# A change to a kernel

A Trainium2 kernel in raw Bass. Each change is traced through the code before it is run; then its result is given, and at the end why.

## The inputs

From the reference program:

~~~python
D_MODEL = 1024
BATCH = 1
SEQ = 512
DEPTH = 2
HEAD_DIM = 64
N_HEADS = D_MODEL // HEAD_DIM
N_MIXERS = 4
GROUP_HEADS = N_HEADS // N_MIXERS
GROUP_WIDTH = GROUP_HEADS * HEAD_DIM
D_FF = 4 * D_MODEL
NORM_EPS = 1e-6
Q_BLOCK = 128
NEG_INF = -1e30
FORCE = 1e30
TINY = 1e-30
N_BUCKETS = 32
MAX_DISTANCE = 128
N_BIAS_HEADS = 3 * GROUP_HEADS
MOBA_BLOCK = 256
MOBA_TOPK = 3
MOBA_Q_CHUNK = 64
NSA_KV_DIM = HEAD_DIM
CMP_LEN = 32
CMP_STRIDE = 16
CMP_HIDDEN = 256
SLC_LEN = 64
SLC_TOPN = 4
WINDOW = 512
DIFF_HALF = HEAD_DIM // 2
SPLIT_SIZES = ((GROUP_WIDTH,) * 3
               + (GROUP_WIDTH,) * 3
               + (GROUP_WIDTH,)
               + (NSA_KV_DIM,) * 6
               + (3 * GROUP_HEADS,)
               + (GROUP_WIDTH,) * 3)
D_IN = sum(SPLIT_SIZES)
D_FF_2 = 2816
D_POOL = 256
POOL_WINDOWS = (2, 4, 8, 16)
POOL_GROUP = D_POOL // len(POOL_WINDOWS)
D_CONV = 256
CONV_WIDTH = 3
NA_HEADS = 8
NA_HEAD_DIM = 64
D_NA = NA_HEADS * NA_HEAD_DIM
def setup_inputs(seed=0):
    out = dict(first_inputs(seed))
    for name, value in second_inputs(seed + 1).items():
        if name != "x":
            out[name + "_2"] = value
    return out
def setup_inputs(seed=0):
    import zlib
    import numpy as np
    out = dict(_drawn_inputs(seed))
    spreads = {}
    factors = {'cmp_pos_k': 23.094,
     'cmp_pos_v': 3.044,
     'diff_lambda': 15.2,
     'pool_scale_2': 3.249,
     'rpb_2': 64.0}
    for name, (base, spread) in spreads.items():
        noise = np.random.default_rng([zlib.crc32(name.encode()), seed]).standard_normal(out[name].shape)
        drawn = base * np.exp(spread * noise) if base else spread * noise
        out[name] = jnp.asarray(drawn.astype(out[name].dtype))
    for name, factor in factors.items():
        out[name] = (out[name] * factor).astype(out[name].dtype)
    return out
~~~

## The kernel

This version passes the check below. Parts that the changes do not touch are left out, as marked.

~~~python
import math
from collections import namedtuple
from contextlib import ExitStack
import numpy as np
import concourse.bass as bass
from concourse import mybir
ALU = mybir.AluOpType
ACT = mybir.ActivationFunctionType
AX = mybir.AxisListType
F32 = mybir.dt.float32
F32R = mybir.dt.float32r
P = 128
# ... lines 13 to 16 left out
NC = D_MODEL // P
HEAD = 64
HEADS = 4
# ... lines 20 to 28 left out
CMP_LEN, CMP_STRIDE, CMP_HIDDEN = 32, 16, 256
# ... lines 30 to 33 left out
DIFF_HALF = HEAD // 2
ALPHA = (2.0 * DEPTH) ** 0.25
POOL_WINDOWS = (2, 4, 8, 16)
GRID_W = 64
GRID_H = SEQ // GRID_W
# ... lines 39 to 44 left out
NA_TILES = ((0, 2), (0, 3), (1, 3), (2, 2))
NA_KEYS = [n * P for _, n in NA_TILES]
NA_RUNS = ((1, 0, 3), (2, 3, 4), (2, 1, 3), (0, 0, 2), (3, 2, 4))
NA_REACH = 3 * NA_COLS
NA_EDGE = 2 * NA_COLS
NA_BIAS = GRID_H * (NA_REACH + 2 * NA_EDGE)
assert GRID_W == NT * NA_COLS and NA_COLS * GRID_H == P
# ... lines 52 to 54 left out
assert sum(PARTS2) * P == D_FF2
SLOTS = 4
BLOCKS_AT = 12 * SEQ
PIECE = NC * P
R_ATT, R_OUT = 8, NC // SLOTS
R_UP, R_DOWN = PART // SLOTS, NC // SLOTS
ROUND_OUT = R_ATT
ROUND_MLP = ROUND_OUT + R_OUT
R_PART1 = R_UP + R_DOWN
ROUNDS1 = ROUND_MLP + PARTS1 * R_PART1
# ... lines 65 to 71 left out
ROUND_B2 = DEPTH * ROUNDS1
# ... lines 73 to 97 left out
NA_AT = {name: n for n, name in enumerate(NA_ORDER)}
assert len(NA_ORDER) == NA_PIECES
STATS = 8
GATE_LOW = 32
A_ORDER = ("c s w g p0 p1 C0 C1 v0 C2 C3 q0 C4 C5 k0 C6 C7 v1 "
           "q1 k1 v2 q2 k2 v3 q3 k3 v4 q4 k4 v5 q5 k5").split()
A_AT = {name: n for n, name in enumerate(A_ORDER)}
A_BANK = {name: n for n, name in enumerate(name for name in A_ORDER if name[0] != "C")}
assert len(A_ORDER) == R_ATT * SLOTS
STREAM = A_ORDER[A_AT["k2"]:]
# ... lines 108 to 112 left out
N_UNITS = len(UNITS)
N_STEPS = N_UNITS + 3
STAGES_A = 8
FIRST = [min(u for u, x in enumerate(UNITS) if x.stage == stage) for stage in range(STAGES_A)]
LAST = [max(u for u, x in enumerate(UNITS) if x.stage == stage) for stage in range(STAGES_A)]
CHUNK = [4, 5, 0, 1, 6, 7, 2, 3]
def group_of(u):
    return UNITS[u].stage, UNITS[u].part if UNITS[u].kind == "nsa" else 0
GROUP_START = [max(v for v in range(u + 1) if v == 0 or group_of(v - 1) != group_of(v)) for u in range(N_UNITS)]
ENDS_GROUP = [u == N_UNITS - 1 or group_of(u) != group_of(u + 1) for u in range(N_UNITS)]
TURNED = 13 * P
STICKS = range(FIRST[2], LAST[3] + 1)
RING = 4
def ring_slot(u):
    if u < STICKS.start:
        return u % RING
    if u in STICKS:
        return 1 + (u - STICKS.start) % (RING - 1)
    return (0, 3, 1, 2)[(u - STICKS.stop) % RING]
# ... lines 132 to 150 stand in the diff
    for name, w in widths.items():
        out[name] = (at, at + w)
        at += w
    return out, at
CONST, CONST_W = columns(ident=P, ones=P, neg_rows=12, head_ones=P, strict=SEQ, cover=N_SLC, past=NT * N_SLC,
                         force=NT * N_SLC, earlier=N_SLC * N_SLC, inv_count=2 * SEQ, mask_inner=NA_REACH, mask_first=NA_EDGE, mask_last=NA_EDGE)
PAR1, PAR1_W = columns(norm_attn=NC, norm_mlp=NC, final_norm=NC, pos=CMP_LEN, subln=1, lam_init=2,
                       lam=4 * DIFF_HALF, w2k=2 * HEAD, w2v=2 * HEAD)
PAR2, PAR2_W = columns(ln_g=3 * NC, ln_b=3 * NC, pool_scale=2, conv=6, pool_w=2 * HEAD)
def emit(nc, x_in, weights, const_in, bucket_in, par1_in, par2_in, table_in, rpb_in, out):
    with ExitStack() as ctx:
        def sb(name, shape, dtype=F32):
            return ctx.enter_context(nc.sbuf_tensor(name, shape, dtype))
        def sem(name):
            return ctx.enter_context(nc.semaphore(name))
# ... lines 166 to 208 left out
        def cut(n):
            place[0] += n
            assert place[0] <= 32 * SEQ
# ... lines 212 to 215 left out
        assert place[0] == BLOCKS_AT
# ... lines 217 to 226 left out
        assert raw_at + raw_size == place[0]
        rpb_raw = big[:, raw_at:raw_at + raw_size].rearrange("p (h r k) -> p h r k", h=NA_HEADS, r=GRID_H)
        pair_bias = cut(2 * NA_BIAS).rearrange("p (h k) -> p h k", h=2)
        cuts = (0, GRID_H * NA_REACH, GRID_H * (NA_REACH + NA_EDGE), NA_BIAS)
        inner_bias, first_bias, last_bias = (
            pair_bias[:, :, a:b].rearrange("p h (r k) -> p h r k", r=GRID_H) for a, b in zip(cuts, cuts[1:]))
        pcT = cut(SEQ)
        assert place[0] <= 32 * SEQ
        turned = [a[:, 0:TURNED].rearrange("p (b s) -> p b s", s=P) for a in (turned0, turned1)]
        def turned_tile(hh, t, first, n):
            at = 3 * first + t
            return turned[hh][:, at:at + 3 * (n - 1) + 1:3, :]
        def turned_row(hh, key, first, last):
            return turned[hh][:, 3 * key + first:3 * key + last, :].rearrange("p b s -> p (b s)")
# ... lines 241 to 270 left out
        def bit(n):
            place2[0] += n
            assert place2[0] <= 1024
# ... lines 274 to 280 left out
        rank = bit(NT * N_SLC).rearrange("p (t j) -> p t j", t=NT)
        sel_neg = bit(NT * N_SLC).rearrange("p (t j) -> p t j", t=NT)
        cmax, csum = bit(NT * HEADS), bit(NT * HEADS)
        eps_norm, eps_ln, one_col = bit(1), bit(1), bit(1)
        lam_prod = bit(2 * DIFF_HALF)
        gx = bit(4 * CMP_PAD).rearrange("p (g n) -> p g n", g=4)
        gt = bit(4 * CMP_PAD).rearrange("p (g n) -> p g n", g=4)
        h1v = sb("h1v", [P, 2, HEADS, CMP_PAD])
        vc_diag = sb("vc_diag", [P, GROUP])
        beats = score[:, 0, :].rearrange("p (b n) -> p b n", b=2)
        share = sb("share", [P, P], F32R)
        tab33 = sb("tab33", [N_BUCKETS + 1, 12])
        def bank(name):
            return ctx.enter_context(nc.psum_tensor(name, [P, SEQ], F32))
        acc = [bank("acc0"), bank("acc1")]
        scp = [bank("score0"), bank("score1")]
# ... lines 297 to 303 stand in the diff
        x_loaded = [sem(f"x_loaded{t}") for t in range(NT)]
        par_loaded, rpb_loaded = sem("par_loaded"), sem("rpb_loaded")
        split_done, high_done = sem("split_done"), sem("high_done")
        op_raw, op_hi, op_lo = sem("op_raw"), sem("op_hi"), sem("op_lo")
        last_squared, next_rounded = sem("last_squared"), sem("next_rounded")
        centre_summed, centre_ready, centre_out, first_centred = (
            sem("centre_summed"), sem("centre_ready"), sem("centre_out"), sem("first_centred"))
        squares_added, ln_total, mean_squared, var_ready = (
            sem("squares_added"), sem("ln_total"), sem("mean_squared"), sem("var_ready"))
        hid_ready, relu_ready = sem("hid_ready"), sem("relu_ready")
        bias_stored = [sem(f"bias_stored{n}") for n in range(3)]
        rows_stored, t5_loaded, stored = sem("rows_stored"), sem("t5_loaded"), sem("stored")
        pe_end, act_end, dve_end, pool_end = sem("pe_end"), sem("act_end"), sem("dve_end"), sem("pool_end")
        x_turned, vec_ready, vec_copied, tab_set = (sem("x_turned"), sem("vec_ready"), sem("vec_copied"),
                                                            sem("tab_set"))
        scaled_hi, scaled_lo, out_done = sem("scaled_hi"), sem("scaled_lo"), sem("out_done")
# ... lines 320 to 327 left out
        bias_loaded = [None if a is None else sem(f"bias_loaded{n}") for n, a in enumerate(stage_bias)]
# ... lines 329 to 372 left out
        def _(sp):
            first = CONST["neg_rows"][1]
            sp.dma_start(const[:, 0:first], const_in[:, 0:first]).then_inc(const_loaded, 16)
            def piece(offset, width, slot, split):
                if split is not None:
                    sp.wait_ge(split_done, split)
                sp.dma_start(wraw[:, slot, 0:width], bass.AP(weights.tensor, offset, [[width, P], [1, width]])
                             ).then_inc(w_loaded[slot], 16)
            size = P * PIECE
            for t in range(NT):
                if t < SLOTS - 1:
                    piece(t * size, PIECE, t, None)
                sp.dma_start(big[:, t * D_MODEL:(t + 1) * D_MODEL], x_in[t * P:(t + 1) * P, :]).then_inc(x_loaded[t], 16)
            piece((SLOTS - 1) * size, PIECE, SLOTS - 1, None)
            sp.dma_start(const[:, first:], const_in[:, first:]).then_inc(const_rest, 16)
# ... lines 388 to 392 left out
            for n in range(SLOTS, 6 * SLOTS):
                piece(n * size, PIECE, n % SLOTS, n - SLOTS + 1)
# ... lines 395 to 397 left out
                elif n >= 2 * SLOTS and n % 2 == 0:
                    spread(later[(n - 2 * SLOTS) // 2], 1)
            with sp.Fori(6, DEPTH * ROUNDS1) as r:
                for s in range(SLOTS):
                    piece(r * (SLOTS * size) + s * size, PIECE, s, r * SLOTS + s - SLOTS + 1)
# ... lines 403 to 407 left out
            with sp.Fori(0, DEPTH) as layer:
                at, rounds = DEPTH * ROUNDS1 * SLOTS * size, ROUND_B2
                for k, w in runs:
                    with sp.Fori(0, k) as r:
                        for s in range(SLOTS):
                            piece(layer * layer_size + r * (SLOTS * P * w) + (at + s * P * w), w, s,
# ... lines 414 to 416 left out
            for s in range(SLOTS - 1):
                last = DEPTH * (ROUNDS1 * SLOTS * size + layer_size)
                piece(last + s * size, PIECE, s, (ROUND_B2 + DEPTH * ROUNDS2 - 1) * SLOTS + s + 1)
            for half, t, copied in [(0, t, (out_copied[0], t + 1)) for t in range(NT)] + [
# ... lines 421 to 423 left out
                cols = slice(half * SEQ, (half + 1) * SEQ)
# ... lines 425 to 427 left out
        def _(pe):
            def product(slot, rnd, accum, n=NC, hi=opH, lo=opL, ready=None):
                pe.wait_ge(split_done, rnd * SLOTS + slot + 1)
                for k in range(n):
                    if ready is not None:
                        pe.wait_ge(*ready(k))
                    w = slice(k * P, (k + 1) * P)
# ... lines 435 to 437 left out
                mm.then_inc(pieces_done, 1)
            def group(j, rnd, gp, n=NC, hi=opH, lo=opL, ready=None):
                pe.wait_ge(evacuated[j % 2], gp + j // 2)
                product(j, rnd, acc[j % 2], n, hi, lo, ready)
            def four(rnd, gp, n=NC, hi=opH, lo=opL, ready=None):
                for j in range(SLOTS):
                    group(j, rnd, gp, n, hi, lo, ready if j == 0 else None)
# ... lines 445 to 448 left out
            def first_groups(n, rnd, gp, banks, folded=None):
# ... lines 450 to 452 left out
                for k in range(NC):
                    pe.wait_ge(op_hi, n * NC + (k + 1))
                    w = slice(k * P, (k + 1) * P)
                    for j, bank in enumerate(banks):
# ... lines 457 to 459 left out
                for j, bank in enumerate(banks):
# ... lines 461 to 464 left out
                    mm.then_inc(pieces_done, 1)
            def centred_group(d, rounds, gp, n, hi, lo, m):
# ... lines 467 to 469 left out
                for k in range(n):
                    w = slice(k * P, (k + 1) * P)
# ... lines 472 to 481 left out
                pe.matmul(accum, share[:, :], centre[:, :], start=False, stop=True).then_inc(pieces_done, 1)
            def keep_warm(rnd, count):
                pe.wait_ge(split_done, rnd * SLOTS + 1)
                for _ in range(count):
# ... lines 486 to 504 left out
            def rest_of(fill):
                for _ in fill:
                    pass
            def half_of(a, hh):
                return a[HEAD * hh:HEAD * (hh + 1)]
            def q_tile(hh, t, q=qT):
                return half_of(q, hh)[:, t * P:(t + 1) * P]
            def v_head(hh, v=v_nat):
                return lambda j: v[:, j, HEAD * hh:HEAD * (hh + 1)]
            def three(accum, slot, w, k, first, last, hi=opH, lo=opL):
                pe.matmul(accum, wH[:, slot, w], hi[:, k, :], start=first, stop=False)
                pe.matmul(accum, wH[:, slot, w], lo[:, k, :], start=False, stop=False)
                return pe.matmul(accum, wL[:, slot, w], hi[:, k, :], start=False, stop=last)
            def attention(layer):
                at = layer * MAPS1
                done, gp = layer * (ROUNDS1 * SLOTS), layer * GPS1 + GP_SETUP
                def open_piece(name):
                    m = A_BANK[name]
# ... lines 523 to 539 stand in the diff
                def turn_values(core):
                    pe.wait_ge(v_ready, layer * 6 + (core + 1))
                    if core > 0:
                        pe.wait_ge(v_copied, layer * 6 + core)
                    for t in range(NT):
                        mm = pe.transpose(spare[:, t * P:(t + 1) * P], vT[:, t * P:(t + 1) * P], ident)
                    mm.then_inc(v_turned, 1)
                per = PIECE // CMP_HIDDEN
                def compress(n):
                    slot = A_AT[f"C{n}"] % SLOTS
                    pe.wait_ge(split_done, done + (A_AT[f"C{n}"] + 1))
                    for k in range(per):
                        l = n * per + k
                        w = slice(k * CMP_HIDDEN, (k + 1) * CMP_HIDDEN)
                        to = scp[0][:, 0:CMP_HIDDEN]
                        pe.matmul(to, blk[:, l, :], wH[:, slot, w], start=l == 0, stop=False)
                        mm = pe.matmul(to, blk[:, l, :], wL[:, slot, w], start=False, stop=l == CMP_LEN - 1)
                    mm.then_inc(pieces_done, 1)
                pe.wait_ge(gate_folded, layer + 1)
                first_groups(layer * SPLITS1, layer * ROUNDS1, gp, acc + trp, A_AT["g"])
                rest_of(pieces(("p0", "p1")))
# ... lines 561 to 566 left out
                for t in range(NT):
                    for first in (0, GATE_LOW):
                        mm = pe.matmul(outp[:, t * P:t * P + 3 * HEADS], side[:, 3, t * P:(t + 1) * P],
                                       ident[:, first:first + 3 * HEADS], start=first == 0, stop=first > 0)
                mm.then_inc(ns_turned, 1)
                pe.wait_ge(blocks_ready, layer + 1)
                for name in A_ORDER[A_AT["C0"]:A_AT["q1"]]:
                    if name[0] == "C":
                        compress(int(name[1]))
                    else:
                        rest_of(piece(name))
                    if name == "k0":
                        turn_values(0)
                fill = pieces(("q1", "k1", "v2", "q2"))
                next(fill)
# ... lines 582 to 587 left out
                for _ in range(3):
                    next(fill)
# ... lines 590 to 599 left out
                for _ in range(3):
                    next(fill)
# ... lines 602 to 610 left out
                for _ in range(3):
                    next(fill)
                for n, src, to in ((0, pc, trp[1]), (1, pcg, trp[0])):
# ... lines 614 to 618 left out
                    if n == 0:
                        next(fill)
# ... lines 621 to 625 left out
                rest_of(fill)
                def scores(u):
# ... lines 628 to 635 left out
                    for b in range(2):
                        if u >= 1:
                            pe.wait_ge(biased, at + (2 * u + b - 1))
                        if x.kind == "nsa":
                            q, k, rows_of = side[:, 4 + x.pair, :], side[:, 1 + x.part, :], slice(HEAD * b, HEAD * (b + 1))
                        else:
                            q, k, _ = cores[x.stage - 2]
                            first = HEAD * x.part + DIFF_HALF * b if x.kind == "diff" else HEAD * b
                            rows_of = slice(first, first + (DIFF_HALF if x.kind == "diff" else HEAD))
# ... lines 645 to 678 left out
                                v = cores[x.stage - 2][2][:, j, HEAD * hh:HEAD * (hh + 1)]
                            mm = pe.matmul(half_of(outp, hh)[:, j * P:SEQ], v, turned_row(hh, j, j, NT),
                                           start=opens and j == 0, stop=closes and j == NT - 1)
                            if j == NT - 1:
                                mm.then_inc(pv_done, u + 1 - start)
                def out_group(d, order, first_block, first_piece, m):
                    pe.wait_ge(evacuated[m % 2], gp + m // 2)
                    for n, k in enumerate(order):
                        block = first_block + n
                        index = R_ATT * SLOTS + first_piece + block // NC
                        if block % NC == 0 or n == 0:
                            pe.wait_ge(split_done, done + (index + 1))
                        if d == 0:
                            pe.wait_ge(mix_lo, layer * NC + (MIX_ORDER.index(k) + 1))
                        w = slice(block % NC * P, (block % NC + 1) * P)
# ... lines 694 to 721 stand in the diff
                        if i == PIECE_STEP.get(f"v{core}", -2) + 2:
                            turn_values(core)
                    for pair in range(PAIRS):
                        if i == LAST[4 + pair] + 5:
                            pe.wait_ge(v_copied, layer * 6 + 6)
                            pe.wait_ge(df_sq, layer * PAIRS + pair + 1)
                            pe.matmul(spare[:, :], c("head_ones"), rows[:, 0, :], start=True, stop=True
                                      ).then_inc(df_sum, 1)
                rest_of(fill)
                rest_of(outs)
                for d in range(NC):
                    rest_of(out_group(d, MIX_ORDER[OUT_A:], d * OUT_B, OUT_A, 24 + NC + d))
                finish(pe, pe_end)
            def na_piece(layer, n):
                pe.wait_ge(evacuated[n % 2], layer * GPS2 + (GP_B2 + GP_NA + n // 2))
                pe.wait_ge(split_done, layer * (ROUNDS2 * SLOTS) + ((ROUND_B2 + ROUND_NA) * SLOTS + n + 1))
                slot, accum = n % SLOTS, acc[n % 2][:, :]
                for k in range(NC):
                    w = slice(k * P, (k + 1) * P)
# ... lines 741 to 743 left out
                    if k == NC - 1:
                        mm.then_inc(pieces_done, 1)
                    if k in (2, 5, NC - 1):
                        yield
# ... lines 748 to 752 left out
            def neighbourhood(layer):
# ... lines 754 to 757 left out
                def scores(u):
                    pair, t = u // NT, u % NT
                    q, kk, _ = na_qkv(pair)
# ... lines 761 to 779 left out
                def values(pair):
# ... lines 781 to 785 left out
                    for n, (key, first, last) in enumerate(NA_RUNS):
                        for hh in range(2):
                            mm = pe.matmul(outp[HEAD * hh:HEAD * (hh + 1), first * P:last * P], v_head(hh, v)(key),
                                           turned_row(hh, key, first, last), start=n == 0, stop=n == len(NA_RUNS) - 1)
                            if n == len(NA_RUNS) - 1:
                                mm.then_inc(pv_done, NT)
                def fills():
                    for n in range(3, NA_PIECES):
                        yield from na_piece(layer, n)
                first_groups(layer * SPLITS2 + SPLIT_B2, layer * ROUNDS2 + (ROUND_B2 + ROUND_NA), gp, acc + [outp])
                na_turn_values(layer, 0)
                fill = fills()
                for i in range(NA_STEPS):
                    if i < NA_UNITS:
                        scores(i)
                    next(fill, None)
# ... lines 802 to 805 left out
                    next(fill, None)
                    if i % NT == 2 and i // NT + 1 < NA_PAIRS:
                        na_turn_values(layer, i // NT + 1)
                    next(fill, None)
# ... lines 810 to 816 left out
            def ffn(split, rounds, gps, hids, m):
                for part, (r_gu, n) in enumerate(zip(R_GU, PARTS2)):
# ... lines 819 to 823 left out
                    if part == len(PARTS2) - 1:
                        for d in range(NC):
                            if d < 2:
                                group(d, rounds + r_gu, gps + n, n, hidH, hidL,
# ... lines 828 to 867 left out
            with pe.Fori(0, DEPTH) as layer:
                stage = layer * STAGES1 + 1
                attention(layer)
                rounds, gps = layer * ROUNDS1 + ROUND_MLP, layer * GPS1 + (GP_SETUP + GP_MLP)
                group(0, rounds, gps, NC, scaledH, scaledL, lambda k: (scaled_lo, layer * NC + (k + 1)))
                settle(pe, (stat_ready, layer * 2 + 1))
                pe.matmul(scp[0][:, :], ones, stat, start=True, stop=True).then_inc(summed, 1)
                for j in range(1, SLOTS):
                    group(j, rounds, gps, NC, scaledH, scaledL)
# ... lines 877 to 879 left out
                with pe.Fori(1, PARTS1) as part:
                    rounds = layer * ROUNDS1 + part * R_PART1 + ROUND_MLP
# ... lines 882 to 885 left out
                norm(layer * 2 + 2, layer + 1, layer * ROUNDS1 + ROUNDS1)
# ... lines 887 to 909 left out
        def _(act):
# ... lines 911 to 926 left out
            def centred_squares(m, gp, rounds):
                def next_high(d):
                    rnd, slot = rounds + d // SLOTS, d % SLOTS
                    act.wait_ge(w_loaded[slot], rnd * 16 + 32)
                    act.wait_ge(pieces_done, rnd * SLOTS + (slot + 1))
# ... lines 932 to 967 left out
            def load_stage_bias(stage):
                first = {0: HEADS, 4: 2 * HEADS, 6: 0}[stage // 2 * 2]
                load_t5(stage_bias[stage], first + stage % 2 * 2, 2, bias_loaded[stage])
            def attention(layer):
                at = layer * MAPS1
                done = layer * (ROUNDS1 * SLOTS)
                def high_for(n):
                    slot = n % SLOTS
                    settle(act, (w_loaded[slot], layer * (ROUNDS1 * 16) + (n // SLOTS * 16 + 32)),
                           (pieces_done, done + (n + 1)))
                    copy(wH[:, slot, :], wraw[:, slot, :]).then_inc(high_done, 1)
                def out_of(name):
                    m = A_BANK[name]
                    act.wait_ge(pieces_done, done + (A_AT[name] + 1))
# ... lines 982 to 984 left out
                    elif name[0] in "qk":
# ... lines 986 to 989 left out
                    elif name[0] == "p":
# ... lines 991 to 1000 left out
                for name in ("c", "s", "w", "g", "p0", "p1"):
                    out_of(name)
                    high_for(A_AT[name])
# ... lines 1004 to 1014 left out
                for name in A_ORDER[A_AT["C0"]:A_AT["v1"]]:
                    if name[0] != "C":
                        out_of(name)
                    if name != "C7":
                        high_for(A_AT[name])
                    if name == "k0":
                        values_by_key(0)
                act.wait_ge(pieces_done, done + (A_AT["C7"] + 1))
                copy(rows[:, 1, 0:CMP_HIDDEN], scp[0][:, 0:CMP_HIDDEN]).then_inc(hid_out, 1)
                high_for(A_AT["C7"])
                out_of("v1")
                high_for(A_AT["v1"])
# ... lines 1027 to 1036 left out
                high_for(A_AT["q1"])
                act.wait_ge(cmp_kv, layer + 1)
                for half in range(2):
                    rows_of = slice(HEAD * half, HEAD * (half + 1))
                    copy(kc_diag[rows_of, CMP_PAD * half:CMP_PAD * half + N_CMP], scp[0][rows_of, 0:N_CMP])
                for h in range(HEADS):
                    to = slice(h * CMP_PAD, (h + 1) * CMP_PAD)
# ... lines 1044 to 1046 left out
                high_for(A_AT["k1"])
# ... lines 1048 to 1053 left out
                high_for(A_AT["v2"])
# ... lines 1055 to 1060 left out
                high_for(A_AT["q2"])
# ... lines 1062 to 1080 left out
                                       accum_out=denom[:, m:m + 1]
                                       ).then_inc(exped, 1)
                def stick_weights(u):
                    x, pb = UNITS[u], 2 * SLOT_OF[u]
                    t = ring[:, pb:pb + 2, 0:tiles_of(x)]
                    act.wait_ge(sb_arg, layer * (PAIRS * NT) + (u - FIRST[2] + 1))
                    act.activation(t, t, ACT.Exp).then_inc(normed, 2)
                def turned_out(u):
                    x = UNITS[u]
                    if 0 < u == GROUP_START[u]:
                        act.wait_ge(pv_done, at + 2 * u)
                    for b in range(1 if x.kind == "diff" else 2):
                        act.wait_ge(transposed, at + (2 * u + 2 if x.kind == "diff" else 2 * u + b + 1))
                        copy(turned_tile(x.part if x.kind == "diff" else b, x.t, 0, x.t + 1), by_key(trp[b], x.t + 1)
                             ).then_inc(pt_ready, 2 if x.kind == "diff" else 1)
# ... lines 1096 to 1101 stand in the diff
                    else:
                        act.wait_ge(stage_read, layer * STAGES_A + (CHUNK.index(k) + 1))
                    copy(opH[:, k, :], mixT[:, k, :]).then_inc(mix_hi, 1)
                for i in range(N_STEPS):
                    if i < N_UNITS:
                        exponential(i)
                    if 2 <= i < N_UNITS + 2:
                        turned_out(i - 2)
                    if 1 <= i <= N_UNITS and UNITS[i - 1].kind == "stick":
                        stick_weights(i - 1)
                    for name in STREAM:
                        if i == PIECE_STEP[name] + 1:
                            out_of(name)
                            high_for(A_AT[name])
                    for core in range(2, 6):
                        if i == PIECE_STEP.get(f"v{core}", -2) + 3:
                            values_by_key(core)
                    for stage, step in ((4, 17), (5, 25), (6, 33), (7, 41)):
                        if i == step:
                            act.wait_ge(bias_stored[2 if stage < 6 else 0], 16 * HEADS)
                            load_stage_bias(stage)
                    if i == 4:
                        act.wait_ge(lam_dots, layer + 1)
                        act.activation(lam2, lam_tmp, ACT.Exp).then_inc(lam_exps, 1)
                    for pair in range(PAIRS):
                        if i == LAST[4 + pair] + 4:
                            act.wait_ge(stage_read, layer * STAGES_A + (5 + pair))
                            act.activation(rows[:, 0, :], mixT[:, 6 + pair, :], ACT.Square).then_inc(df_sq, 1)
                        if i == LAST[4 + pair] + 6:
                            act.wait_ge(df_sum, layer * PAIRS + pair + 1)
                            power(rows[:, 1, :], spare[:, :], 1.0 / HEAD, lam_eps, df_rstd)
# ... lines 1133 to 1145 stand in the diff
                    act.activation(scaledH[:, k, :], xT[:, k, :], ACT.Copy, scale=p1("norm_mlp")[:, k:k + 1]
                                   ).then_inc(scaled_hi, 1)
                    if k >= 3:
                        settle(act, (square_added, layer * (NC - 1) + (k - 2)))
                    act.activation(stat if k == 0 else chunk_squares[:, k % 2, :], xT[:, k, :], ACT.Square
                                   ).then_inc(chunk_squared, 1)
                    if (k + 1) * OUT_B // NC > k * OUT_B // NC:
                        high_for(R_ATT * SLOTS + OUT_A + k * OUT_B // NC)
                finish(act, act_end)
            def neighbourhood(layer):
                mb = layer * (2 * NA_UNITS) + DEPTH * MAPS1
                tb = layer * (2 * NA_UNITS) + DEPTH * TRS1
                def out_of(n):
                    name = NA_ORDER[n]
                    act.wait_ge(pieces_done, layer * (ROUNDS2 * SLOTS) + ((ROUND_B2 + ROUND_NA) * SLOTS + n + 1))
                    q, kk, _ = na_qkv(int(name[1]))
# ... lines 1162 to 1166 left out
                    elif name[0] == "k":
                        copy(kk.rearrange("p (c r) -> p r c", r=GRID_H), by_row).then_inc(done, 1)
                    elif name[0] == "v":
# ... lines 1170 to 1186 left out
                def turned_out(u):
                    first, n = NA_TILES[u % NT]
                    if u > 0 and u % NT == 0:
                        act.wait_ge(pv_done, tb + (2 * u))
                    for hh in range(2):
                        act.wait_ge(transposed, tb + (2 * u + hh + 1))
                        copy(turned_tile(hh, u % NT, first, n), by_key(trp[hh], n)).then_inc(pt_ready, 1)
# ... lines 1194 to 1210 left out
            def ffn(stage, rounds, count, m, at, which):
                def gate(r, j, src):
                    settle(act, (pieces_done, r * SLOTS + rounds * SLOTS + 2 * j + 1),
                           *[(evacuated[1], r * 2 + count)][j:])
# ... lines 1215 to 1217 left out
                for part, (r_gu, n) in enumerate(zip(R_GU, PARTS2)):
                    if part == 0:
                        for j, src in enumerate((acc[0], trp[0])):
# ... lines 1221 to 1224 left out
                    rounds, count = rounds + r_gu + R_DOWN, count + n + NC // 2
                act.preload_act_table_set("natural_log_exp_and_others")
                centred_squares(m, count - NC // 2, rounds - R_DOWN)
# ... lines 1228 to 1297 left out
        def _(dve):
            def split(rnd, slot):
                dve.wait_ge(w_loaded[slot], rnd * 16 + 32)
                dve.wait_ge(pieces_done, rnd * SLOTS + slot + 1)
# ... lines 1302 to 1384 left out
            def attention(layer):
                at = layer * MAPS1
                gp = layer * GPS1 + GP_SETUP
                def split_for(n):
                    slot = n % SLOTS
                    dve.wait_ge(high_done, layer * ((R_ATT + R_OUT) * SLOTS) + (n + 1))
                    dve.tensor_tensor(wL[:, slot, :], wraw[:, slot, :], wH[:, slot, :].bitcast(F32), ALU.subtract
                                      ).then_inc(split_done, 1)
                def build_blocks():
# ... lines 1394 to 1401 left out
                    diagonal = [(slice(HEAD * kv, HEAD * (kv + 1)), slice(CMP_PAD * kv, CMP_PAD * kv + N_CMP))
# ... lines 1403 to 1411 left out
                def compressed_bias():
                    settle(dve, (t5_loaded, layer * 16 + 16))
                    for t in range(NT):
                        n = (t + 1) * P // CMP_STRIDE - 1
                        first = (NT - 1 - t) * P + CMP_LEN - 1
                        dve.tensor_copy(cmp_bias[:, t, :, 0:n],
                                        t5_nsa[:, :, first:first + (n - 1) * CMP_STRIDE + 1:CMP_STRIDE])
# ... lines 1419 to 1421 left out
                split_for(0)
                split_for(1)
                build_blocks()
                for n in range(2, 7):
                    split_for(n)
# ... lines 1427 to 1430 left out
                for n in range(7, 15):
                    split_for(n)
                compressed_bias()
                for n in range(15, 18):
                    split_for(n)
# ... lines 1436 to 1452 left out
                split_for(A_AT["q1"])
# ... lines 1454 to 1464 left out
                split_for(A_AT["k1"])
# ... lines 1466 to 1478 left out
                split_for(A_AT["v2"])
# ... lines 1480 to 1502 left out
                split_for(A_AT["q2"])
                def add_bias(u):
                    x = UNITS[u]
                    width = tiles_of(x)
                    for b in range(2):
                        m = (2 * u + b) % STATS
                        waits = [(scores_ready, at + (2 * u + b + 1))]
                        if x.kind == "stick":
                            if u == STICKS.start:
                                waits.append((transposed, at + 2 * (LOGITS_HELD + 1)))
                            elif u >= STICKS.start + 2:
# ... lines 1514 to 1532 left out
                def weigh(u):
# ... lines 1534 to 1550 left out
                    col = slice(m, m + 2)
# ... lines 1552 to 1555 left out
                    if x.kind == "nsa":
                        first = (1 + x.part) * HEADS + x.pair * 2
                        dve.tensor_tensor(recip[:, col], recip[:, col], gates[:, x.t, first:first + 2], ALU.mult)
# ... lines 1559 to 1583 left out
                    dve.scalar_tensor_tensor(lam_one, lam2[:, 0:1], p1("lam_init")[:, 0:1], lam2[:, 1:2], ALU.add,
                                             ALU.subtract)
                    dve.drain()
                    dve.scalar_tensor_tensor(lam_scale, lam_one, -1.0, lam_one, ALU.mult, ALU.max)
                    dve.drain()
                    dve.tensor_scalar(lam_scale, lam_scale, 1.0, None, ALU.max)
                    dve.drain()
                    dve.reciprocal(lam_scale, lam_scale)
                    dve.drain()
                    dve.tensor_tensor(lam_one, lam_one, lam_scale, ALU.mult)
                    dve.tensor_scalar(lam_eps, lam_scale, lam_scale, NORM_EPS, ALU.mult, ALU.mult)
                    dve.tensor_tensor(subln, p1("subln"), p1("lam_init")[:, 1:2], ALU.mult)
                def mix_low(n):
                    k = MIX_ORDER[n]
                    dve.wait_ge(mix_hi, layer * NC + (n + 1))
                    dve.tensor_tensor(opL[:, k, :], mixT[:, k, :], opH[:, k, :].bitcast(F32), ALU.subtract
# ... lines 1600 to 1609 stand in the diff
                    dve.scalar_tensor_tensor(scaledL[:, k, :], xT[:, k, :], p1("norm_mlp")[:, k:k + 1],
                                             scaledH[:, k, :].bitcast(F32), ALU.mult, ALU.subtract
                                             ).then_inc(scaled_lo, 1)
                for i in range(N_STEPS):
                    if i < N_UNITS:
                        add_bias(i)
                    if 1 <= i <= N_UNITS:
                        weigh(i - 1)
                    if i == FIRST[2] - 1:
                        dve.memset(one_row, 1.0)
                    if i == 2:
                        lam_products()
                    if i == 5:
                        lam_factors()
                    for stage in range(STAGES_A):
                        if i == LAST[stage] + 3:
                            heads_of(stage)
                    for name in STREAM:
                        if i == PIECE_STEP[name] + 2:
                            split_for(A_AT[name])
                    for pair in range(PAIRS):
                        if i == LAST[4 + pair] + 7:
                            dve.wait_ge(df_rstd, layer * PAIRS + pair + 1)
                            dve.scalar_tensor_tensor(mixT[:, 6 + pair, :], mixT[:, 6 + pair, :], subln, rows[:, 1, :],
                                                     ALU.mult, ALU.mult).then_inc(df_done, 1)
# ... lines 1635 to 1652 stand in the diff
                        scaled_low(d - 1)
                    last = (d + 1) * OUT_B // NC > d * OUT_B // NC
                    if last and d < NC - 1:
                        split_for(R_ATT * SLOTS + OUT_A + d * OUT_B // NC)
                scaled_low(NC - 1)
                split_for((R_ATT + R_OUT) * SLOTS - 1)
                finish(dve, dve_end)
            def neighbourhood(layer):
                mb = layer * (2 * NA_UNITS) + DEPTH * MAPS1
                tb = layer * (2 * NA_UNITS) + DEPTH * TRS1
                gp = layer * GPS2 + (GP_B2 + GP_NA)
                def split_for(n):
                    split(layer * ROUNDS2 + (ROUND_B2 + ROUND_NA + n // SLOTS), n % SLOTS)
                def landed(name):
                    n = NA_AT[name]
# ... lines 1668 to 1686 left out
                def normalise(u):
                    m = 2 * u
                    col = slice(m % STATS, m % STATS + 2)
# ... lines 1690 to 1718 left out
                split_for(0)
                split_for(1)
                for i in range(NA_STEPS):
                    if i < NA_UNITS:
                        add_bias(i)
                    split_for(i + 2)
# ... lines 1725 to 1735 left out
            def add_tile(rounds, r, j, scale):
                dve.wait_ge(pieces_done, r * SLOTS + rounds * SLOTS + j + 1)
# ... lines 1738 to 1756 left out
            def ffn(stage, rounds, silu, m, which, at, par_at=None):
                def hidden(r, j, src):
                    split(r + rounds, 2 * j)
                    dve.wait_ge(silu_ready, silu + r * 2 + j + 1)
                    dve.wait_ge(pieces_done, r * SLOTS + rounds * SLOTS + 2 * j + 2)
# ... lines 1762 to 1769 left out
                for part, (r_gu, n) in enumerate(zip(R_GU, PARTS2)):
                    if part == 0:
                        for j, src in enumerate((acc[1], trp[1])):
# ... lines 1773 to 1803 left out
            with dve.Fori(0, DEPTH) as layer:
                stage = layer * STAGES1 + 1
                begin(dve, stage + ST_ATT)
                gate = slice(A_AT["g"], A_AT["g"] + 1)
# ... lines 1808 to 1815 left out
                with dve.Fori(0, PARTS1) as part:
                    rounds = layer * ROUNDS1 + part * R_PART1 + ROUND_MLP
                    tiles = layer * (PARTS1 * PART) + part * PART
                    for j in range(PART):
                        waits = [(pieces_done, rounds * SLOTS + (j + 1)), (rstd_ready, layer * 2 + 2)]
# ... lines 1821 to 1852 left out
        def _(pool):
# ... lines 1854 to 1873 left out
            def window_means(i):
# ... lines 1875 to 1884 left out
                for w in POOL_WINDOWS[0:2 * i + 2]:
                    lo, hi = (1, 0) if w == 2 else (w // 4, w // 4)
                    to = 1 if at != 1 else 2
                    span = slice(border // 2, wide - border // 2)
# ... lines 1889 to 1892 left out
                    if w in POOL_WINDOWS[2 * i:2 * i + 2]:
                        g = slice(HEAD * done, HEAD * (done + 1))
# ... lines 1895 to 1901 left out
            with pool.Fori(0, DEPTH) as layer:
# ... lines 1903 to 1913 left out
                for u, x in enumerate(UNITS):
# ... lines 1915 to 1945 left out
            for layer in range(DEPTH):
# ... lines 1947 to 1953 left out
                for pair in range(NA_PAIRS):
                    for to, cols, mask, last in ((first_bias, slice(NA_COLS, NA_REACH), "mask_first", 0),
                                                 (inner_bias, slice(0, NA_REACH), "mask_inner", 2),
                                                 (last_bias, slice(0, NA_EDGE), "mask_last", 3)):
# ... lines 1958 to 1977 left out
def _constants():
# ... lines 1979 to 1998 left out
    counts = [np.clip(t - w // 2 + w, 0, SEQ) - np.clip(t - w // 2, 0, SEQ) for w in POOL_WINDOWS]
    inv = 1.0 / np.stack(counts)
    put("inv_count", np.stack([np.repeat(inv[0:2], HEAD, 0), np.repeat(inv[2:4], HEAD, 0)], 1))
    qc, kc = np.arange(P)[:, None] % NA_COLS, np.arange(GRID_W)[None]
    for name, tile in (("first", 0), ("inner", 1), ("last", NT - 1)):
        left = np.clip(tile * NA_COLS + qc - NA_COLS // 2, 0, GRID_W - NA_COLS)
        first, n = NA_TILES[tile]
        mask = np.where((kc >= left) & (kc < left + NA_COLS), 0.0, NEG)
        put(f"mask_{name}", mask[:, first * NA_COLS:(first + n) * NA_COLS])
# ... lines 2008 to 2012 left out
def _pieces(inputs):
# ... lines 2014 to 2020 left out
    for l in range(DEPTH):
# ... lines 2022 to 2029 left out
        for name in A_ORDER:
# ... lines 2031 to 2033 left out
            elif name[0] == "p":
                put(cols(6, n))
            elif name in ("c", "s", "w"):
                put(cols(7 + 2 * "csw".index(name), 0))
            elif name == "g":
                put(gate_cols)
            else:
                first = (0, 14, 3)[n // 2]
                put(cols(first + "qkv".index(name[0]), n % 2))
        w_out = g["w_out"][l]
        for order in (MIX_ORDER[0:OUT_A], MIX_ORDER[OUT_A:]):
            tiles = [w_out[k * P:(k + 1) * P, d * P:(d + 1) * P] for d in range(NC) for k in order]
# ... lines 2046 to 2106 left out
def kernel(**inputs):
    import concourse.bacc as bacc
    from concourse.bass_utils import run_bass_kernel_spmd
# ... lines 2110 to 2131 left out
~~~

## The check

Each version is built for the chip and then run in the instruction-level simulator with its race detector on. The run must end, and the outputs must be finite and agree with the reference within bounds. A version can fail by a data race, a semaphore race, a deadlock, NaN or inf, wrong values, a read of memory that it has not written, or a refusal by the build. The simulator fills memory that was never written with NaN and refuses most reads of bytes that still belong to an earlier tile.

## Change 1, to the kernel above

~~~diff
--- before.py
+++ after.py
@@ -132,19 +132,21 @@
 SLOT_OF = [ring_slot(u) for u in range(N_UNITS)]
 HELD_BY = [max([v for v in range(u) if SLOT_OF[v] == SLOT_OF[u]], default=None) for u in range(N_UNITS)]
 LOGITS_HELD = max(u for u in range(STICKS.start) if SLOT_OF[u] == 0)
-THIRD_STEP = [2 * x for x in range(8)] + [16 + x * 8 // 11 for x in range(11)] + [24 + x * 15 // 11 for x in range(11)]
-assert len(THIRD_STEP) == 3 * len(STREAM)
-PIECE_STEP = {name: THIRD_STEP[3 * n + 2] for n, name in enumerate(STREAM)}
+def spread_over(counts, first):
+    return [first + i for i, n in enumerate(counts) for _ in range(n)]
+FILL_STEP = spread_over((2, 2, 2, 2, 2, 2, 0, 2, 2, 2, 0, 3, 2, 2, 0, 3,
+                         4, 4, 4, 4, 4, 4, 3, 4, 4, 4, 2, 2, 2, 2, 2, 2, 1), 0)
+assert len(FILL_STEP) == NC * len(STREAM)
+PIECE_STEP = {name: FILL_STEP[NC * n + NC - 1] for n, name in enumerate(STREAM)}
 MIX_ORDER = CHUNK
-OUT_A, OUT_B = 5, 3
+OUT_A, OUT_B = 4, 4
 assert OUT_A + OUT_B == NC
-HALF_STEP = [40 + y * 11 // 14 for y in range(2 * NC)]
-def half_from(y):
-    return y // 2 * OUT_A + (3 if y % 2 else 0)
+OUT_STEP = spread_over((2, 0, 2, 2, 2, 2, 2, 2, 2, 1, 2, 2, 2, 1, 2, 2, 2, 2), 33)
+assert len(OUT_STEP) == OUT_A * NC
 def closes_piece(y):
-    return half_from(y + 1) // NC > half_from(y) // NC
-HIGH_STEP = [37, 37, 38, 38, 39, 47, 47]
-LOW_STEP = [38, 38, 39, 39, 39, 47, 48]
+    return (y + 1) % NC == 0
+HIGH_STEP = [31, 31, 31, 32, 39, 47, 47]
+LOW_STEP = [31, 32, 32, 33, 40, 47, 48]
 MAPS1 = NORMS1 = TRS1 = 2 * N_UNITS
 def columns(**widths):
     at, out = 0, {}
@@ -297,7 +299,7 @@
         trp = [bank("trans0"), bank("trans1")]
         outp, spare = bank("outp"), bank("spare")
         w_loaded = [sem(f"w_loaded{s}") for s in range(SLOTS)]
-        pieces_done = sem("pieces_done")
+        pieces_done, half_streamed = sem("pieces_done"), sem("half_streamed")
         evacuated = [sem("evacuated0"), sem("evacuated1")]
         const_rest = sem("const_rest")
         const_loaded, table_loaded = sem("const_loaded"), sem("table_loaded")
@@ -523,17 +525,20 @@
                     pe.wait_ge(evacuated[m % 2], gp + m // 2)
                     pe.wait_ge(split_done, done + (A_AT[name] + 1))
                     return A_AT[name] % SLOTS, acc[m % 2][:, :]
-                def piece(name):
+                def piece(name, cuts=(2, 5, NC - 1)):
                     slot, to = open_piece(name)
-                    for k in range(NC):
-                        mm = three(to, slot, slice(k * P, (k + 1) * P), k, k == 0, k == NC - 1)
-                        if k == NC - 1:
+                    order = MIX_ORDER if name == STREAM[-1] else range(NC)
+                    for n, k in enumerate(order):
+                        mm = three(to, slot, slice(k * P, (k + 1) * P), k, n == 0, n == NC - 1)
+                        if n == NC - 1:
                             mm.then_inc(pieces_done, 1)
-                        if k in (2, 5, NC - 1):
+                        elif name == STREAM[-1] and n == OUT_A - 1:
+                            mm.then_inc(half_streamed, 1)
+                        if n in cuts:
                             yield
-                def pieces(names):
+                def pieces(names, cuts=(2, 5, NC - 1)):
                     for name in names:
-                        yield from piece(name)
+                        yield from piece(name, cuts)
                 def landed(name):
                     m = A_BANK[name]
                     pe.wait_ge(evacuated[m % 2], gp + (m // 2 + 1))
@@ -694,28 +699,25 @@
                         mm = three(acc[m % 2][:, :], index % SLOTS, w, k, n == 0, n == len(order) - 1)
                         if block % NC == NC - 1:
                             mm.then_inc(pieces_done, 1)
-                        if n in (2, len(order) - 1):
-                            yield
-                    if d < NC - 1:
+                        yield
+                    if d % 2 == 0:
                         mm.then_inc(out_done, 1)
                 def first_outs():
                     for d in range(NC):
                         yield from out_group(d, MIX_ORDER[0:OUT_A], d * OUT_A, 0, 24 + d)
-                fill, outs = pieces(STREAM), first_outs()
+                fill, outs = pieces(STREAM, range(NC)), first_outs()
                 for i in range(N_STEPS):
                     if i < N_UNITS:
                         scores(i)
-                    thirds, halves = THIRD_STEP.count(i), HALF_STEP.count(i)
-                    if thirds > 0:
-                        next(fill)
-                    elif halves > 0:
-                        next(outs)
+                    for n in range(2):
+                        if n < FILL_STEP.count(i):
+                            next(fill)
+                        elif n < FILL_STEP.count(i) + OUT_STEP.count(i):
+                            next(outs)
                     if i >= 3 and ENDS_GROUP[i - 3]:
                         values(i - 3)
-                    for _ in range(thirds - 1):
-                        next(fill)
-                    for _ in range(halves if thirds else halves - 1):
-                        next(outs)
+                    for n in range(2, FILL_STEP.count(i) + OUT_STEP.count(i)):
+                        next(fill if n < FILL_STEP.count(i) else outs)
                     if 2 <= i < N_UNITS + 2:
                         turn(i - 2)
                     for core in range(2, 6):
@@ -1096,6 +1098,8 @@
                 def mix_high(n):
                     k = MIX_ORDER[n]
                     if n == 0:
+                        act.wait_ge(half_streamed, layer + 1)
+                    elif n == OUT_A:
                         act.wait_ge(pieces_done, done + R_ATT * SLOTS)
                     if k in (6, 7):
                         act.wait_ge(df_done, layer * PAIRS + (k - 5))
@@ -1133,13 +1137,13 @@
                     for n, step in enumerate(HIGH_STEP):
                         if i == step:
                             mix_high(n)
-                    for y, step in enumerate(HALF_STEP):
+                    for y, step in enumerate(OUT_STEP):
                         if i == step + 1 and closes_piece(y):
-                            high_for(R_ATT * SLOTS + half_from(y) // NC)
+                            high_for(R_ATT * SLOTS + y // NC)
                 mix_high(NC - 1)
-                for y, step in enumerate(HALF_STEP):
+                for y, step in enumerate(OUT_STEP):
                     if step + 1 >= N_STEPS and closes_piece(y):
-                        high_for(R_ATT * SLOTS + half_from(y) // NC)
+                        high_for(R_ATT * SLOTS + y // NC)
                 gps = layer * GPS1 + (GP_SETUP + 12 + NC // 2)
                 for k in range(NC):
                     settle(act, (evacuated[k % 2], gps + (k // 2 + 1)))
@@ -1600,10 +1604,10 @@
                                       ).then_inc(mix_lo, 1)
                 def add_group(group):
                     m, d = 24 + group, group % NC
-                    if d < NC - 1:
-                        dve.wait_ge(out_done, layer * (2 * NC - 2) + (group // NC * (NC - 1) + d + 1))
+                    if d % 2 == 0:
+                        dve.wait_ge(out_done, layer * NC + (group // 2 + 1))
                     else:
-                        dve.wait_ge(pieces_done, layer * (ROUNDS1 * SLOTS) + R_ATT * SLOTS + (NC if group >= NC else OUT_A))
+                        dve.wait_ge(pieces_done, layer * (ROUNDS1 * SLOTS) + R_ATT * SLOTS + (group // 2 + 1))
                     dve.tensor_tensor(xT[:, d, :], acc[m % 2][:, :], xT[:, d, :], ALU.add).then_inc(evacuated[m % 2], 1)
                 def scaled_low(k):
                     settle(dve, (scaled_hi, layer * NC + (k + 1)))
@@ -1635,18 +1639,18 @@
                     for n, step in enumerate(LOW_STEP):
                         if i == step:
                             mix_low(n)
-                    for y, step in enumerate(HALF_STEP):
-                        if i == step + 1 and y % 2:
-                            add_group(y // 2)
+                    for y, step in enumerate(OUT_STEP):
+                        if i == step + 1 and y % OUT_A == OUT_A - 1:
+                            add_group(y // OUT_A)
                         if i == step + 2 and closes_piece(y):
-                            split_for(R_ATT * SLOTS + half_from(y) // NC)
-                for y, step in enumerate(HALF_STEP):
-                    if y == 2 * NC - 1:
+                            split_for(R_ATT * SLOTS + y // NC)
+                for y, step in enumerate(OUT_STEP):
+                    if y == OUT_A * NC - 1:
                         mix_low(NC - 1)
-                    if step + 1 >= N_STEPS and y % 2:
-                        add_group(y // 2)
+                    if step + 1 >= N_STEPS and y % OUT_A == OUT_A - 1:
+                        add_group(y // OUT_A)
                     if step + 2 >= N_STEPS and closes_piece(y):
-                        split_for(R_ATT * SLOTS + half_from(y) // NC)
+                        split_for(R_ATT * SLOTS + y // NC)
                 for d in range(NC):
                     add_group(NC + d)
                     if d > 0:
~~~

### Trace

1. Hunks in order.
 - Tables: `FILL_STEP` (80 entries, one per k block) replaces `THIRD_STEP`; `OUT_STEP` (32 entries) replaces `HALF_STEP`; `OUT_A, OUT_B` go from 5, 3 to 4, 4; the first four entries of `HIGH_STEP` and `LOW_STEP` move earlier.
 - New semaphore `half_streamed`.
 - `piece` yields per block for the pieces in `STREAM`, and `k5` walks chunks in `MIX_ORDER`, incrementing `half_streamed` at n = 3.
 - `out_group` yields every block; `out_done` is incremented for even d only. The step loop takes counts from the new tables.
 - ACT: `mix_high(0)` waits `half_streamed`, `mix_high(4)` waits `pieces_done`; the `high_for` indices are `y // NC`.
 - DVE: `add_group` waits and the `add_group`/`split_for` steps change.
 - Touched: opH, opL, acc0, acc1, wH, wL, wraw, xT, and indirectly the q, k, v buffers through `PIECE_STEP`.

2. Do the counts meet the asserts? STREAM runs from k2 (A_AT 22) to k5 (31), 10 names, so 80 entries are needed. Running sums of the fill counts: step 3: 8, step 8: 16, step 13: 25, 16: 32, 18: 40, 20: 48, 23: 59, 25: 67, 28: 73, 31: 79, 32: 80. The out counts reach 8 at step 37, 16 at 41, 24 at 46 and 32 at 50. Both asserts hold. `PIECE_STEP` becomes k2 3, v3 8, q3 13, k3 16, v4 18, q4 20, k4 23, v5 25, q5 28, k5 32. The UNITS lines are left out; the bias loads and old tables fit 48 units, N_STEPS 51, with stages starting at 0, 8, 16, 20, 24, 32, 40, 44.

3. Can `next` run off a generator? Each step calls `next(fill)` exactly `FILL_STEP.count(i)` times, the first two before `values` and the rest after; the totals are 80 and 32. `first_outs` yields 8 × 4 = 32. Step 32 has one fill and no outs, step 33 two outs, so nothing is swapped. The `mm.then_inc(out_done, 1)` after the last yield is attached when the generator resumes; `mm` is a local of that group, so the increment lands on the right matmul. `rest_of(outs)` finishes the generator.

4. May chunks of opH be overwritten before k5 has finished? `mix_high(0..3)` writes chunks 4, 5, 0, 1. k5 reads in order 4, 5, 0, 1, 6, 7, 2, 3, and the increment sits on the last of the three matmuls for n = 3. The Trainium skill's TensorE page says matmuls complete in program order, so all reads of those four chunks, opL included, precede it. ACT waits `half_streamed >= layer + 1`, one increment per layer. n = 4 waits `pieces_done >= done + 32`, which is k5's own increment, and 5 to 7 follow on ACT. opL is written after `mix_hi`, so it inherits the order. Block 75 (n = 3) is issued at step 30, and ACT asks at step 31. Start flag is `n == 0`, stop is `n == NC - 1`, right for the permuted order.

5. Do the out counters agree? First half: `first_block = d * 4`, so block % 8 == 7 falls on the last block of odd d: pieces 32 to 35. Second half: `first_piece` 4, blocks d * 4 + n, pieces 36 to 39. Even d gives 4 + 4 = 8 `out_done` per layer, and DVE waits `layer * NC + group // 2 + 1`: group 0: 1, group 6: 4, group 8: 5, group 14: 8. Odd groups wait piece 32 + `group // 2 + 1`: group 1: 33, group 7: 36, group 15: 40. No matmul takes both increments, and every value is produced by PE alone. The counts are exact.

6. Does weight packing follow? `_pieces` forms tiles for k in `MIX_ORDER[0:OUT_A]` per d, 32 tiles, four whole pieces, then the other four chunks. That matches the order in `out_group`.

7. Are all splits issued once and in order? `high_for` 32 at step 38, 33 at 42, 34 at 47; y = 31 has step 50, so 35 comes after the loop. The last ACT loop fires for k = 1, 3, 5, 7 with 36 to 39. DVE: 32 at 39, 33 at 43, 34 at 48, 35 after the loop; then d = 1, 3, 5 give 36 to 38 and the final line 39. `add_group` runs at 36, 38, 40, 42, 45, 47, 49, and group 7 after the loop. `mix_low(7)` stands at y == 31, before it, and nothing in first_outs needs it.

8. Can PE block on work behind it? A piece opens on the bank of the piece two before, evacuated by ACT at `PIECE_STEP + 1`. ACT step t + 1 contains `turned_out(t - 1)`, which needs PE's `turn(t - 1)` in PE step t + 1, after all the step's fills. So opening at t + 1 would deadlock and t + 2 is safe. Opens: q3 9 (k2 done 3), k3 13 (8), v4 17 (13), q4 19 (16), k4 21 (18), v5 23 (20), q5 25 (23), k5 28 (25). The tightest is q5: exactly t + 2. ACT step 24 needs PE steps to 24 and DVE step 24, none of which is visibly behind PE step 25. Split waits: k4 needs q3's split at DVE step 15, v5 18, q5 20, k5 22. All earlier than the opens.

9. The same for outs. Opens of groups 0 to 7: 33, 36, 38, 40, 42, 44, 47, 49. Group d needs the add of d - 2: group 2 at 38 against 36, 3 at 40 against 38, 4 at 42 against 40, 5 at 44 against 42, 6 at 47 against 45, 7 at 49 against 47. Always two steps. Group 0 needs q5 evacuated at 29 and group 1 k5 at 33. `mix_lo` 1 to 4 come at DVE steps 31, 32, 32, 33; PE needs the fourth at step 35. Piece 32 is split at 25 and piece 35 at 34.

10. Are the mix sources ready? `stage_read` for stages 0 to 3 comes from `heads_of` at 10, 18, 22, 26, before step 31. n = 4 (chunk 6) at 39 follows `df_done` at DVE 38; n = 5 at 47 follows 46; n = 6 at 47 follows stage 6's heads at 46. No cycle.

11. Do earlier pieces overwrite live q, k or v? q3's copy moves from step 17 to 14, v4's `values_by_key` from 23 to 21, q5's from 34 to 29. If core 4's v shared bytes with core 0's, the copy at 21 would precede stage 2's `values` at PE step 22. The lines that define `cores` and the q/k branch of `out_of` are left out. That the cores share no bytes is not proven. `turn_values` still waits `v_ready` and `v_copied`, so vT is read only after it is written and `spare` stays guarded; the df matmul waits `v_copied` 6, reached near step 28, ahead of step 36.

12. Does adding to xT from step 36 disturb a reader? Printed attention code reads opH and opL for projections, and xT only after the evacuation waits. DVE reads one acc bank while PE fills the other, and each reopening waits `evacuated`, so no PSUM collision.

13. Weighing: counters, generators, packing and schedule distances all close. The riskiest new access is ACT's write of opH chunks 4, 5, 0, 1 while k5 still streams, closed by `act.wait_ge(half_streamed, layer + 1)`. What remains is the unseen layout of the cores, where an overlap could appear as a data race or as wrong values. The forecast is a pass.

Verdict before the run: it passes the check (chance of passing: 77 in 100).

### Result

The version passed the check. It also gave the right result on a Trainium2 chip.

## Why change 1 passed

A near version deadlocked:

~~~text
DeadlockException: Deadlock detected!
simulate(): machine quiescent with 8 timeline(s) still parked — deadlock:
  Core 0: ACT waits for PE, PE waits for ACT.
  The program has branches, so an instruction said to be still to come may never run.
  Core 0: ACT is stuck at I-11486 (Activation, kernel.py:914): transposed (Sem181) is 36 and must be >= 37. PE I-1623 (Matmult, kernel.py:661) adds 1 on each pass of its loop, and PE is stuck in that loop at I-2112; 143 more instructions would add to it.
[cut]
~~~

From that version to this one:

~~~diff
--- before.py
+++ after.py
@@ -136,5 +136,5 @@
     return [first + i for i, n in enumerate(counts) for _ in range(n)]
 FILL_STEP = spread_over((2, 2, 2, 2, 2, 2, 0, 2, 2, 2, 0, 3, 2, 2, 0, 3,
-                         4, 4, 3, 5, 6, 2, 1, 5, 6, 3, 2, 3, 2, 2, 1, 2, 1), 0)
+                         4, 4, 4, 4, 4, 4, 3, 4, 4, 4, 2, 2, 2, 2, 2, 2, 1), 0)
 assert len(FILL_STEP) == NC * len(STREAM)
 PIECE_STEP = {name: FILL_STEP[NC * n + NC - 1] for n, name in enumerate(STREAM)}
@@ -142,5 +142,5 @@
 OUT_A, OUT_B = 4, 4
 assert OUT_A + OUT_B == NC
-OUT_STEP = spread_over((3, 0, 2, 2, 2, 2, 2, 2, 2, 0, 2, 2, 2, 0, 2, 3, 3, 1), 33)
+OUT_STEP = spread_over((2, 0, 2, 2, 2, 2, 2, 2, 2, 1, 2, 2, 2, 1, 2, 2, 2, 2), 33)
 assert len(OUT_STEP) == OUT_A * NC
 def closes_piece(y):
~~~

The tightest place is the reopening of an accumulator bank by a streamed piece. `open_piece` waits `evacuated[m % 2]` for the piece two before. ACT frees that bank in `out_of(name)` at `PIECE_STEP[name] + 1`, but only after `turned_out(i - 2)` in the same step. That call waits for PE's `turn(i - 2)`, which PE issues after all the step's fills. This order, printed in the code, gives the rule: a piece finished at step t may be followed on its bank no earlier than t + 2.

The near table sums to 44 at step 19 and 50 at step 20. v4 (40th block) ends at 19, and k4's first block (49th) falls in step 20, t + 1. PE then waits in front of `turn(18)`, while ACT's step 20, after `exponential(20)`, runs `turned_out(18)` ahead of `out_of("v4")`, needing `2 * 18 + 1` = 37. The message shows ACT with `transposed` at 36 and 37 needed. That I-2112 is PE's `evacuated` wait is likely; the message does not name its semaphore.

In the passing table `4, 4, 4, 4, 4, 4, 3, 4, 4, 4` ends v4 at 18 and opens k4 at 21. The closest reopening is q5 at 25 after k4 at 23, exactly t + 2.

The trace in hindsight. Step 8 decided it: "opening at t + 1 would deadlock and t + 2 is safe", with the opens from q3 to k5 listed and the tightest at q5. The near run is that t + 1 case, on k4 after v4. Recounted, the fill and out sums, the opens, the `add_group` steps and the split indices all agree with the code.



Steps 2 and 10 infer the 48 units and stage starts from left-out lines. Step 11 leaves open the sharing of q, k and v buffers. The pass shows no race reported there in the simulator; it does not reveal the layout. The chip gave the right result too.

To carry over. When a change retimes fills within a software-pipelined step loop, list for each piece the step where it opens its bank and the step where the previous user is evacuated, and check that the evacuating engine's earlier waits in that step do not need work queued behind the opening.
